# A change to a kernel

A Trainium2 kernel in Tile. Each change is traced through the code before it is run; then its result is given, and at the end why.

## The inputs

From the reference program:

~~~python
D_MODEL = 1024
BATCH = 1
SEQ = 256
DEPTH = 2
N_META = 16
DN_HEADS = 4
DN_DK = 128
DN_DV = 128
DN_KEY = DN_HEADS * DN_DK
DN_VAL = DN_HEADS * DN_DV
CONV_W = 4
CHUNK = 64
SA_HEADS = 8
SA_DH = 64
SA_W = SA_HEADS * SA_DH
IDX_HEADS = 8
IDX_DH = 64
K_MAX = 256
Q_BLOCK = 128
ROPE_THETA = 10000.0
MIX_W = DN_VAL + SA_W
N_GROUPS = 4
EXP_PER_GROUP = 8
N_EXPERTS = N_GROUPS * EXP_PER_GROUP
TOP_K_IN_GROUP = 2
D_EXPERT = 256
DEEPNORM_ALPHA = (2.0 * DEPTH) ** 0.25
DEEPNORM_BETA = (8.0 * DEPTH) ** -0.25
SPLIT_SIZES = (DN_KEY, DN_KEY, DN_VAL, DN_VAL, DN_HEADS, DN_HEADS,
               SA_W, SA_W, SA_W, IDX_HEADS * IDX_DH, IDX_DH, IDX_HEADS)
SPLIT_POINTS = tuple(int(s) for s in np.cumsum(SPLIT_SIZES)[:-1])
D_IN_PROJ = int(sum(SPLIT_SIZES))
VALUE_COLS = (2, 8)
F32 = jnp.float32
MEM_LEN = 256
NSA_HEADS = 8
NSA_GROUPS = 2
NSA_HEAD_DIM = 64
CMP_BLOCK = 32
CMP_STRIDE = 16
CMP_HIDDEN = 4 * NSA_HEAD_DIM
SEL_BLOCK = 64
N_SEL = 16
WINDOW = 512
GLA_HEADS = 4
def setup_inputs(seed=0):
    out = dict(first_inputs(seed))
    for name, value in second_inputs(seed + 1).items():
        if name != "x":
            out[name + "_2"] = value
    return out
def setup_inputs(seed=0):
    import zlib
    import numpy as np
    out = dict(_drawn_inputs(seed))
    spreads = {}
    factors = {'dn_norm_g': 5.228,
     'b_grp': 5.007,
     'b_rtr': 4.242,
     'ln_mix_2': 5.64,
     'b_merge_2': 8.0,
     'nsa_q_norm_2': 8.0,
     'nsa_k_norm_2': 8.0,
     'cmp_pe_2': 29.596,
     'gla_b_gate_2': 8.0,
     'gla_norm_2': 8.0,
     'mem_norm_2': 8.0,
     'mem_q_norm_2': 8.0,
     'mem_k_norm_2': 8.0,
     'ln_mlp_2': 3.414}
    for name, (base, spread) in spreads.items():
        noise = np.random.default_rng([zlib.crc32(name.encode()), seed]).standard_normal(out[name].shape)
        drawn = base * np.exp(spread * noise) if base else spread * noise
        out[name] = jnp.asarray(drawn.astype(out[name].dtype))
    for name, factor in factors.items():
        out[name] = (out[name] * factor).astype(out[name].dtype)
    return out
~~~

## The kernel

This version passes the check below. Parts that the changes do not touch are left out, as marked.

~~~python
from contextlib import ExitStack
import numpy as np
import concourse.bass as bass
import concourse.tile as tile
from concourse import mybir
F32 = mybir.dt.float32
FR = mybir.dt.float32r
BF = mybir.dt.bfloat16
I32 = mybir.dt.int32
AF = mybir.ActivationFunctionType
OP = mybir.AluOpType
AX = mybir.AxisListType
PSUM = bass.MemoryType.PSUM
T1 = 272
NEG = -1.0e30
ALPHA = float((2.0 * 2) ** 0.25)
CAP = 32
_SHAPES = {
    "x": (1, 256, 1024), "meta_tokens": (16, 1024),
    "w_in": (2, 1024, 4176), "conv_w": (2, 4, 1536), "a_log": (2, 4), "dt_bias": (2, 4),
    "dn_norm_g": (2, 128), "w_out": (2, 1024, 1024), "ln1_g": (2, 1024), "ln1_b": (2, 1024),
    "w_grp": (2, 1024, 4), "b_grp": (2, 4), "w_rtr": (2, 1024, 32), "b_rtr": (2, 32),
    "w1": (2, 32, 1024, 256), "w3": (2, 32, 1024, 256), "w2": (2, 32, 256, 1024),
    "ln2_g": (2, 1024), "ln2_b": (2, 1024),
    "mem_2": (1, 256, 1024), "positions_2": (1, 256), "ln_mix_2": (2, 1024),
    "w_in_2": (2, 1024, 6440), "b_merge_2": (2, 3, 1024), "nsa_q_norm_2": (2, 64),
    "nsa_k_norm_2": (2, 3, 64), "cmp_pe_2": (2, 2, 32, 64), "cmp_w1_2": (2, 2, 2048, 256),
    "cmp_w2_2": (2, 2, 256, 64), "gla_w_gate_2": (2, 16, 256), "gla_b_gate_2": (2, 256),
    "gla_norm_2": (2, 128), "mem_norm_2": (2, 1024), "mem_w_kv_2": (2, 1024, 1024),
    "mem_q_norm_2": (2, 128), "mem_k_norm_2": (2, 128), "w_branch_2": (2, 3, 512, 1024),
    "w_out_2": (2, 1024, 1024), "ln_mlp_2": (2, 1024), "w_up_2": (2, 1024, 4096),
    "w_down_2": (2, 4096, 1024),
}
def _consts():
    c = {}
    p = np.arange(128)
    c["ident"] = np.eye(128)
    rot = np.zeros((128, 128))
    for m in range(128):
        if m % 64 < 32:
            rot[m + 32, m] = -1.0
        else:
            rot[m - 32, m] = 1.0
    c["rot"] = rot
    inv = (1.0 / (np.float32(10000.0) ** (np.arange(0, 64, 2, dtype=np.float32) / np.float32(64)))).astype(np.float32)
    ang = (np.arange(T1, dtype=np.float32)[:, None] * inv[None, :]).astype(np.float32)
    ang = np.concatenate([ang] * 4, 1).astype(np.float64)
    c["cos"] = np.cos(ang).T
    c["sin"] = np.sin(ang).T
    same = (p[:, None] // 64) == (p[None, :] // 64)
    c["tc"] = ((p[:, None] <= p[None, :]) & same)
    c["same"] = same
    c["ca"] = np.broadcast_to((p < 64)[:, None], (128, 128))
    c["cb"] = np.broadcast_to((p >= 64)[:, None], (128, 128))
    c["one"] = np.ones((128, 128))
    for s in (1, 2, 4, 8, 16, 32):
        blk = (p[:, None] // (2 * s)) == (p[None, :] // (2 * s))
        c["m%d" % s] = blk & ((p[:, None] // s) % 2 == 1) & ((p[None, :] // s) % 2 == 0)
    c["tcc"] = (p[:, None] % 64) <= p[None, :64]
    key = np.arange(T1)
    c["cb0"] = np.where(key[None, :144] <= 16 + p[:, None], 0.0, NEG)
    c["cb1"] = np.where(key[None, :] <= 144 + p[:, None], 0.0, NEG)
    c["cbm"] = np.where(p[None, :] <= p[:, None], 0.0, NEG)
# ... lines 64 to 71 stand in the diff
    c["cmpm"] = ok
    c["inv"] = np.broadcast_to(np.power(np.float32(500000.0), -np.arange(8, dtype=np.float32) / np.float32(8))[None, :], (128, 8))
    c["rep"] = (p[:, None] == (p[None, :] % 16))
# ... lines 75 to 81 stand in the diff
    names, cols, off = {}, [], 0
    for k in order:
        v = c[k]
        v = np.asarray(v, np.float64).astype(np.float32)
        names[k] = (off, v.shape[1])
        cols.append(v)
        off += v.shape[1]
    cuts = (0, names[rest[0]][0], names[delta[0]][0], names[late[0]][0], off)
    return np.ascontiguousarray(np.concatenate(cols, 1)), names, cuts
class Ctx:
    pass
TOFF = (16, 144, 0)
TP = (128, 128, 16)
def build(tc, A, out, dbg=None, stop=None):
    nc = tc.nc
    es = ExitStack()
    with es:
        K = Ctx()
        K.tc, K.nc, K.A, K.dbg = tc, nc, A, dbg or (lambda *a: None)
        K.c, K.nlo, K.lo_pool, K.wq = {}, 0, 4, None
        K.const = es.enter_context(tc.tile_pool(name="const", bufs=1))
        K.keep = es.enter_context(tc.tile_pool(name="keep", bufs=1))
        K.wp = es.enter_context(tc.tile_pool(name="wring", bufs=4))
        K.ps = es.enter_context(tc.tile_pool(name="psum", bufs=1, space=PSUM))
        st1 = es.enter_context(ExitStack())
        K.keep1 = st1.enter_context(tc.tile_pool(name="keep1", bufs=1))
        K.pt = es.enter_context(tc.tile_pool(name="mem0", bufs=1, side="right"))
        K.mem = {0: mem_tiles(K, K.pt)}
        for l in range(2):
            with ExitStack() as st:
                pool = lambda n: tc.tile_pool(name="%s%d" % (n, l), bufs=1)
                K.hp = st.enter_context(pool("hid"))
                hidden(K, K.hp)
                K.sp = st.enter_context(pool("split"))
                K.p = st.enter_context(pool("mix"))
                mix = [K.p.tile([128, 8, T1], FR, name="mix%d" % i) for i in range(2)]
                if l == 0:
                    setup(K)
                else:
                    for t in range(3):
                        to_T(K, K.y[t], t)
                ring = es.enter_context(ExitStack())
                with ExitStack() as attn:
                    K.p = attn.enter_context(pool("attn"))
                    delta = attn.enter_context(ExitStack())
                    K.pd = delta.enter_context(tc.tile_pool(name="delta%d" % l, bufs=1, side="right"))
                    b1_attention(K, l, mix, {"delta": delta, "ring": ring})
                K.wx = ring.enter_context(tc.tile_pool(name="wringx%d" % l, bufs=RX, side="right"))
                with tc.tile_pool(name="lnj%d" % l, bufs=1, side="right") as K.pj:
                    b1_project(K, l, mix)
# ... lines 132 to 150 left out
        K.lo_pool = 0
        K.sp = es.enter_context(tc.tile_pool(name="splitb", bufs=1, side="right"))
        K.p2 = es.enter_context(tc.tile_pool(name="c2", bufs=1, side="right"))
        K.wq, K.nw = es.enter_context(tc.tile_pool(name="wringq", bufs=2, side="right")), 0
# ... lines 155 to 168 left out
def hidden(K, pool):
    K.hh, K.hl = (pool.tile([128, 8, T1], FR, name=n) for n in ("hh", "hl"))
def mem_tiles(K, pool):
    return pool.tile([128, 4, 256], F32, name="memk"), pool.tile([128, 2, 512], F32, name="memv")
def bank(K, tag="c"):
    return K.ps.tile([128, 512], F32, name="ps_" + tag, tag=tag, bufs=PSB[tag])
# ... lines 175 to 180 left out
def wcols(K, w, c0, n=256):
# ... lines 182 to 184 left out
def wrows(K, w, r0, nk=2):
# ... lines 186 to 188 left out
def split(K, x, shape, pool=None):
# ... lines 190 to 203 left out
def mm3(K, out, a, b, start, stop):
    PE = K.nc.tensor
    PE.matmul(out, a[0], b[0], start=start, stop=False, skip_group_check=True)
    PE.matmul(out, a[0], b[1], start=False, stop=False, skip_group_check=True)
    return PE.matmul(out, a[1], b[0], start=False, stop=stop, skip_group_check=True)
def put(K, dst, src, sl):
    K.nc.scalar.copy(dst[0][sl], src)
    K.nc.vector.tensor_tensor(dst[1][sl], src, dst[0][sl].bitcast(F32), op=OP.subtract)
def load_consts(K, pool, i, eng=None):
    _, names, cuts = _consts()
# ... lines 214 to 219 left out
def setup(K):
    nc, A = K.nc, K.A
    V, S, G, PE = nc.vector, nc.scalar, nc.gpsimd, nc.tensor
    K.y = [(K.keep if i < 2 else K.keep1).tile([128, 1024], F32, name="y%d" % i) for i in range(3)]
    K.yp = [K.keep1.tile([128, 1024], F32, name="yp%d" % i) for i in range(3)]
# ... lines 225 to 233 left out
    K.first = [wcols(K, A["w_in"][0], 512 + 256 * b) for b in range(2)]
    K.identb = K.const.tile([128, 128], BF, name="identb")
    V.tensor_copy(K.identb, c["ident"])
    K.oneb = K.const.tile([128, 128], BF, name="oneb")
    V.tensor_copy(K.oneb, c["one"])
    K.sub = K.const.tile([128, 128], BF, name="sub")
    V.tensor_copy(K.sub, c["su"])
    K.cbmb = K.const.tile([128, 128], BF, name="cbmb")
    V.tensor_copy(K.cbmb, c["cbm"])
    K.nhalf = K.const.tile([128, 1], F32, name="nhalf")
    V.memset(K.nhalf, -0.5)
    K.fcol = K.const.tile([128, 96], F32, name="fcol")
# ... lines 246 to 248 left out
    K.ad = K.const.tile([128, 2, 2, 4], F32, name="ad")
    for i, nm in enumerate(("a_log", "dt_bias")):
# ... lines 251 to 253 left out
    K.rows = K.pt.tile([68, 128], F32, name="rows", tag="ta", bufs=2)
# ... lines 255 to 260 left out
def feature_columns(K):
    V = K.nc.vector
    p = bank(K)
    K.nc.tensor.transpose(p[:, :68], K.rows, K.c["ident"][:68, :68])
    K.lcol = K.const.tile([128, 68], F32, name="lcol")
    V.tensor_copy(K.lcol, p[:, :68])
    K.dng = K.const.tile([128, 2], F32, name="dng")
    K.gcol = K.const.tile([128, 2, 2, 8], F32, name="gcol")
    for i, nm in enumerate(("ln1_g", "ln1_b")):
        K.nc.scalar.dma_start(K.gcol[:, i], K.A[nm].rearrange("l (p k) -> p l k", k=8))
    V.tensor_scalar(K.dng, K.lcol[:, 64:66], 0.5, None, op0=OP.mult)
def to_T(K, src, t):
    P, off = TP[t], TOFF[t]
    for b in range(2):
# ... lines 275 to 277 left out
            K.nc.tensor.transpose(p[:, j * P:(j + 1) * P], src[:P, k * 128:(k + 1) * 128], K.c["ident"][:P, :P])
        put(K, (K.hh, K.hl), p[:, :4 * P].rearrange("p (j q) -> p j q", q=P),
            (slice(None), slice(4 * b, 4 * b + 4), slice(off, off + P)))
def row_bank(K, k, tag):
    ps = bank(K, tag)
    for j in range(4):
        K.nc.tensor.transpose(ps[:, j * 128:(j + 1) * 128], K.lcol[:, k + j:k + j + 1].to_broadcast([128, 128]), K.c["ident"])
# ... lines 285 to 299 left out
def b1_attention(K, l, mix, st):
    nc, A, c = K.nc, K.A, K.c
    V, S, G, PE = nc.vector, nc.scalar, nc.gpsimd, nc.tensor
    p = K.p
    h2 = (K.hh, K.hl)
    w = A["w_in"][l]
    ident = c["ident"]
    tiles = (0, 1, 2) if l == 0 else (0, 1)
    def ws(wt, c0):
        wa = split(K, wt[:, :, c0:c0 + 128], (8, 128))
        ps = bank(K, "d")
# ... lines 311 to 313 left out
    def conv(nm, o, tag, *more):
        x = p.tile([128, 4, T1], F32, name=nm + "T", tag=tag)
# ... lines 316 to 366 left out
        K.ea = K.const.tile([128, 2, 4], F32, name="ea")
# ... lines 368 to 370 left out
    V.tensor_scalar(beta, beta, 0.5, 0.5, op0=OP.mult, op1=OP.add)
# ... lines 372 to 378 left out
    V.tensor_scalar(s_, e, 2.0, None, op0=OP.add)
    V.reciprocal(s_, s_)
    V.tensor_tensor(s_, s_, e, op=OP.mult)
    V.tensor_tensor(s2, s_, s_, op=OP.mult)
# ... lines 383 to 385 left out
    V.scalar_tensor_tensor(pl, pl, 2.0, s_, op0=OP.add, op1=OP.mult)
    V.tensor_scalar(z, z, 0.0, None, op0=OP.max)
    V.tensor_tensor(z, z, pl, op=OP.add)
# ... lines 389 to 417 left out
    K.wb = st["ring"].enter_context(K.tc.tile_pool(name="wringb%d" % l, bufs=RB, side="right"))
    pa = K.pa = st["delta"].enter_context(K.tc.tile_pool(name="attr%d" % l, bufs=1, side="right"))
    def rope(ps, dst, scale=None):
# ... lines 421 to 430 left out
        G.tensor_tensor(dst, dst, t2, op=OP.add)
    K.router = router_weights(K, l, K.hp)
# ... lines 433 to 443 left out
    def indexer():
        for t in (0, 1):
            nk = TOFF[t] + 128
            acc = p.tile([128, T1], F32, name="iacc", tag="cvt", bufs=2)
            for h in range(8):
                b0 = 64 * (h % 2)
                ps = bank(K)
                PE.matmul(ps[:, :nk], iqT[b0:b0 + 64, h // 2, TOFF[t]:TOFF[t] + 128], ikT[b0:b0 + 64, :nk],
# ... lines 452 to 465 left out
    def heads():
        for x, o in ((skT, 2568), (sqT, 2056)):
            for b in range(2):
                wt = wcols(K, w, o + 256 * b)
                for j in range(2):
                    rope(ws(wt, j * 128), x[:, 2 * b + j, :], 0.125 if x is sqT else None)
                    yield
        for b in range(2):
            wt = wcols(K, w, 3080 + 256 * b)
            for j in range(2):
                ps = ws(wt, j * 128)
                raw = p.tile([128, T1], F32, name="rraw", bufs=2)
                S.copy(raw, ps)
                pt = bank(K)
                for t in range(3):
                    PE.transpose(pt[:TP[t], t * 128:(t + 1) * 128], raw[:, TOFF[t]:TOFF[t] + TP[t]], ident)
                ci = 2 * b + j
                for t in range(3):
                    S.copy(vtok[t][:TP[t], ci * 128:(ci + 1) * 128], pt[:TP[t], t * 128:(t + 1) * 128])
                yield
    weave(heads(), indexer(), 1, 2)
    K.w13, K.turn = ([], [], []), 0
    K.memg = mem_kv(K, l, K.wb)
# ... lines 489 to 495 left out
    K.proj = Project(K, l, mix)
# ... lines 497 to 503 left out
def b1_sparse_meta(K, sqT, skT, VB, mix):
    nc, c, p = K.nc, K.c, K.p
    V, S, G, PE = nc.vector, nc.scalar, nc.gpsimd, nc.tensor
    ident = c["ident"][:16, :16]
    st = p.tile([16, 3, 8], F32, name="smst")
    pr = p.tile([16, 8, 16], F32, name="smpr")
    for par in range(2):
        ps = bank(K, "d")
        b0 = 64 * par
        PE.matmul(ps[:16, 0:64], K.identb[:16, :16], K.cbmb[:16, None, :16].to_broadcast([16, 4, 16]), start=True, stop=False,
                  skip_group_check=True)
        for hh in range(4):
            PE.matmul(ps[:16, hh * 16:hh * 16 + 16], sqT[b0:b0 + 64, hh, 0:16], skT[b0:b0 + 64, hh, 0:16],
                      start=False, stop=True, skip_group_check=True)
        pc3 = ps[:16, 0:64].rearrange("p (h n) -> p h n", n=16)
        mx = st[:, 0].rearrange("p (h a) -> p a h", a=2)[:, par]
        V.reduce_max(mx, pc3, axis=AX.X)
        V.tensor_tensor(pr.rearrange("p (h a) n -> p a h n", a=2)[:, par], pc3, mx[:, :, None].to_broadcast([16, 4, 16]),
                        op=OP.subtract)
    S.activation(pr, pr, AF.Exp)
    V.reduce_sum(st[:, 1], pr, axis=AX.X)
# ... lines 525 to 529 left out
    po = bank(K, "o")
    PE.matmul(po[:16], pT, VB.rearrange("p h d -> p (h d)"), start=True, stop=True)
    osa = K.pa.tile([16, 8, 64], F32, name="smo", tag="osa")
    V.tensor_tensor(osa, po[:16].rearrange("p (h d) -> p h d", d=64), st[:, 2, :, None].to_broadcast([16, 8, 64]), op=OP.mult)
# ... lines 534 to 536 left out
    put(K, mix, pt[:, :64].rearrange("p (j q) -> p j q", q=16), (slice(None), slice(4, 8), slice(0, 16)))
def b1_sparse(K, t, sqT, skT, vtok, VB, bias, mix):
    nc, c, p = K.nc, K.c, K.p
    V, S, G, PE = nc.vector, nc.scalar, nc.gpsimd, nc.tensor
    ident = c["ident"]
# ... lines 542 to 544 left out
    po = bank(K, "o")
    st = p.tile([128, 3, 8], F32, name="sst", bufs=2)
    pm = K.pa.tile([128, 8, 16], F32, name="prm")
    for hp in range(4):
        ps = [bank(K, "d"), bank(K, "p")]
        for a in range(2):
            b0 = 64 * a
            PE.matmul(ps[a][:, :nk], sqT[b0:b0 + 64, hp, off:off + 128], skT[b0:b0 + 64, hp, :nk], start=True, stop=False)
# ... lines 553 to 555 left out
        for a in range(2):
            h = 2 * hp + a
            V.reduce_max(st[:, 0, h:h + 1], ps[a][:, :nk], axis=AX.X, negate=True)
# ... lines 559 to 570 left out
        for j in range(nj):
            for a in range(2):
                o = (a * nj + j) * 128
                PE.matmul(po[64 * a:64 * a + 64, hp * 128:hp * 128 + 128], vtok[j][:, (2 * hp + a) * 64:(2 * hp + a) * 64 + 64],
                          pT[:, o:o + 128], start=(hp == 0 and j == 0), stop=False, skip_group_check=True)
# ... lines 576 to 581 left out
    for hp in range(4):
        PE.matmul(po[:, hp * 128:hp * 128 + 128], VB[:, 2 * hp:2 * hp + 2, :].rearrange("p h d -> p (h d)"), pmT,
                  start=False, stop=True, skip_group_check=True)
    pb = bank(K)
    for hp in range(4):
        for a in range(2):
            h = 2 * hp + a
            PE.matmul(pb[64 * a:64 * a + 64, hp * 128:hp * 128 + 128], st[:, 2, h:h + 1].to_broadcast([128, 64]), ident,
                      start=(hp == 0), stop=True, skip_group_check=True)
    o = K.pa.tile([128, 4, 128], F32, name="osa", tag="osa")
    S.copy(o, v3(pb, 128))
    V.tensor_tensor(o, v3(po, 128), o, op=OP.mult)
    put(K, mix, o, (slice(None), slice(4, 8), slice(off, off + 128)))
    yield
def router_weights(K, l, p):
    nc, A = K.nc, K.A
    V, S, G, PE = nc.vector, nc.scalar, nc.gpsimd, nc.tensor
# ... lines 599 to 611 left out
    put(K, wrs, wr, slice(None))
    return wrs, br
class Project:
    def __init__(self, K, l, mix):
        self.K, self.l, self.mix = K, l, mix
# ... lines 617 to 626 left out
    def tile(self, t, k):
        P, off = TP[t], TOFF[t]
        u = self.unit(k)
        for hf in range(2):
            mm3(self.K, self.pd[t][hf][:P], [m[:, k, off:off + P] for m in self.mix], [x[:, hf * 512:(hf + 1) * 512] for x in u],
                k == 0, k == 7)
    def first(self):
        K = self.K
        self.pd = {1: [bank(K, "d") for _ in range(2)], 0: [bank(K) for _ in range(2)]}
# ... lines 636 to 644 left out
    def meta(self, pm, mixm, k):
        wt, kk = self.raw[k]
        for j in range(4):
            self.K.nc.tensor.matmul(pm[32 * j:32 * j + 16, 0:256], mixm[:, k, :], wt[:, kk, j * 256:(j + 1) * 256],
                                    start=(k == 0), stop=(k == 7), skip_group_check=True)
def b1_project(K, l, mix):
    nc, A = K.nc, K.A
    V, S, G, PE = nc.vector, nc.scalar, nc.gpsimd, nc.tensor
    ident = K.c["ident"]
# ... lines 654 to 656 left out
    def norm(t, halves):
# ... lines 658 to 662 left out
        norm_stats(K, K.y[t], P, ss, [K.pj.tile([128, 1024], BF, name="lnj%d" % t)])
        for hf in range(2):
            sl = (slice(0, P), slice(hf * 512, (hf + 1) * 512))
# ... lines 666 to 668 left out
    def logits(t):
        P, off = TP[t], TOFF[t]
        pr = bank(K, "d")
        for k in range(8):
            last = mm3(K, pr[:36, :P], [x[:, k, :] for x in wrs], [x[:, k, off:off + P] for x in (K.hh, K.hl)], k == 0, k == 7)
# ... lines 674 to 680 left out
    if l == 0:
        pm = bank(K, "d")
        mixm = K.pt.tile([128, 8, 16], F32, name="mixm", tag="ta", bufs=2)
        for i in range(2):
            ks = slice(4 * i, 4 * i + 4)
# ... lines 686 to 698 left out
    if pm is not None:
        m = [K.pt.tile([16, 512], F32, name="metap", tag="ta", bufs=2) for _ in range(2)]
# ... lines 701 to 719 left out
def norm_stats(K, y, P, ss, junk, at=0):
    nc = K.nc
    V, S, G = nc.vector, nc.scalar, nc.gpsimd
# ... lines 723 to 725 left out
    for i, j in enumerate(junk):
# ... lines 727 to 732 left out
class Route:
    def __init__(self, K, l):
        self.K, self.l = K, l
# ... lines 736 to 738 left out
        def tile(n, shape, dt=F32):
            return p.tile(shape, dt, name=n, tag=n, bufs=1)
# ... lines 741 to 746 left out
        G = K.nc.gpsimd
# ... lines 748 to 755 left out
    def choose(self, t):
        K, nc = self.K, self.K.nc
        V = nc.vector
        P, lg, (ma, r8, p8, mb, rq, s8, x8, _) = self.parts(t)
        V.max(ma, lg[:, 32:40])
        V.memset(ma[:, 1:8], -BIG)
        V.match_replace(out=r8, in_to_replace=ma, in_values=lg[:, 32:40], imm_value=BIG)
# ... lines 763 to 765 left out
        V.reduce_sum(p8, pd.rearrange("p g e -> p e g"), axis=AX.X)
        V.max(mb, p8)
        V.memset(mb[:, 2:8], -BIG)
        V.match_replace(out=rq, in_to_replace=mb, in_values=p8, imm_value=BIG)
        V.tensor_scalar(s8, rq, BIG, None, op0=OP.is_equal)
# ... lines 771 to 773 left out
    def rank(self, t):
        K, nc, P = self.K, self.K.nc, TP[t]
        V, PE = nc.vector, nc.tensor
        pk = bank(K)
        done = self.seq[:self.seq.index(t)]
        for i, u in enumerate(done):
# ... lines 780 to 782 left out
    def gates(self, t):
        K, nc = self.K, self.K.nc
        V, S = nc.vector, nc.scalar
        P, lg, (ma, r8, p8, mb, rq, s8, x8, _) = self.parts(t)
# ... lines 787 to 790 left out
        V.scalar_tensor_tensor(p8, rq, BIG, p8, op0=OP.is_equal, op1=OP.mult, accum_out=x8[:, 3:4])
# ... lines 792 to 797 left out
class Delta:
    def __init__(self, K, l, t, kT, qT, vT, rr, beta, g):
        self.__dict__.update(K=K, l=l, t=t, kT=kT, qT=qT, vT=vT, rr=rr, beta=beta, g=g)
    TAGS = {"Z": "D", "kbg": "D", "Tm": "DK", "kd": "DK", "vb": "LT"}
    def t3(self, name):
        K, P = self.K, TP[self.t]
        w = 128 if name in ("kd", "kbg", "vb", "qd", "Ux") else min(P, 64)
        return K.pd.tile([128, 4, w], F32, name="%s_%d" % (name, self.t),
                        tag="%s_%d" % (self.TAGS.get(name, name), self.t))
    def pre(self):
        K, l, t, kT, qT, vT, rr, beta, g = (getattr(self, a) for a in ("K", "l", "t", "kT", "qT", "vT", "rr", "beta", "g"))
        nc, c, p = K.nc, K.c, K.pd
        V, S, G, PE = nc.vector, nc.scalar, nc.gpsimd, nc.tensor
        P, off = TP[t], TOFF[t]
        ident = c["ident"][:P, :P]
        sl = slice(off, off + P)
        t3 = self.t3
        W = min(P, 64)
        ch = self.ch = [slice(i, i + W) for i in range(0, P, W)]
        def v3(ps):
            return ps[:P, :4 * W].rearrange("p (h i) -> p h i", i=W)
        def f3(ps):
            return ps[:, :4 * P].rearrange("p (h i) -> p h i", i=P)
        one = c["one"]
# ... lines 822 to 846 left out
        def mm4(lhsT, rhs):
            ps = bank(K)
            for h in range(4):
                for r in ch:
                    PE.matmul(ps[r, h * W:(h + 1) * W], lhsT(r, h), rhs(r, h), start=True, stop=True, skip_group_check=True)
            return v3(ps)
# ... lines 853 to 878 left out
        AT = self.AT = t3("AT")
        ps = bank(K)
        pv = ps[:P, :8 * W].rearrange("p (h a i) -> p h a i", h=4, a=2)
        for h in range(4):
            for r in ch:
                PE.matmul(pv[r, h], kq[:, h, 0, r], kq[:, h, :, r], start=True, stop=True, skip_group_check=True)
        V.tensor_tensor(LT[:P], pv[:, :, 0, :], DK[:P], op=OP.mult)
        V.tensor_tensor(AT[:P], pv[:, :, 1, :], D[:P], op=OP.mult)
# ... lines 887 to 897 left out
            G.tensor_tensor(Tm[r], c["ident"][r, None, r].to_broadcast([W, 4, W]), Z[r], op=OP.subtract)
# ... lines 899 to 917 left out
        ps = bank(K)
# ... lines 919 to 928 left out
        ps = bank(K)
# ... lines 930 to 946 left out
    def run(self, state, zs, mix, want_o):
        K, l, t = self.K, self.l, self.t
        nc, c, p = K.nc, K.c, K.pd
        V, S, G, PE = nc.vector, nc.scalar, nc.gpsimd, nc.tensor
        P, off = TP[t], TOFF[t]
        ident = c["ident"][:P, :P]
        sl = slice(off, off + P)
        kd, u, AT, ex = self.kd, self.u, self.AT, self.ex
# ... lines 955 to 958 left out
        po = bank(K, "p") if want_o else None
# ... lines 960 to 966 left out
        else:
            wT, qd = self.wT, self.qd
            for n in range(2):
                rs = slice(64 * n, 64 * n + 64)
# ... lines 971 to 973 left out
                V.tensor_tensor(u[rs], u[rs], d3(ps[rs]), op=OP.subtract)
                yield
                for h in range(4):
                    PE.matmul(po[rs, h * 128:(h + 1) * 128], qd[:, h, rs], state[:, h, :], start=(h == 0), stop=False,
                              skip_group_check=True)
# ... lines 979 to 981 left out
                for h in range(4):
                    PE.matmul(ps[:, h * 128:(h + 1) * 128], kd[rs, h, :], u[rs, h, :], start=True, stop=True)
# ... lines 984 to 990 left out
        for h in range(4):
            for r in self.ch:
                PE.matmul(po[r, h * 128:(h + 1) * 128], AT[r, h, :], u[r, h, :], start=(P == 16), stop=True,
                          skip_group_check=True)
        st = p.tile([128, 4], F32, name="dnst", bufs=2)
        on = p.tile([128, 4, 128], F32, name="don", tag="don")
        S.activation(on[:P], d3(po[:P]), AF.Square)
        V.reduce_sum(st[:P], on[:P], axis=AX.X)
# ... lines 999 to 1001 left out
        V.tensor_tensor(on[:P], d3(po[:P]), st[:P, :, None].to_broadcast([P, 4, 128]), op=OP.mult)
# ... lines 1003 to 1008 left out
        ml = (slice(None), slice(0, 4), sl)
        S.copy(mix[0][ml], m)
        G.tensor_tensor(mix[1][ml], m, mix[0][ml].bitcast(F32), op=OP.subtract)
# ... lines 1012 to 1030 left out
def b1_moe(K, l):
    nc, A, c, p, R = K.nc, K.A, K.c, K.p, K.R
    V, S, G, PE = nc.vector, nc.scalar, nc.gpsimd, nc.tensor
    y = K.y
    tiles = (0, 1, 2) if l == 0 else (0, 1)
    nt, seq, rk, gate = R.nt, R.seq, R.rk, R.gate
    ident = c["ident"]
# ... lines 1038 to 1056 left out
        ps = bank(K)
# ... lines 1058 to 1069 left out
    def gather(oh):
        hg = K.pe.tile([128, 8, 128], F32, name="hg")
        for kk in range(2):
            ps = bank(K)
            for ts in ((2,), (1, 0)) if nt == 3 else ((1, 0),):
                for k in range(4 * kk, 4 * kk + 4):
                    for t in ts:
                        P = TP[t]
                        PE.matmul(ps[:, (k % 4) * 128:(k % 4) * 128 + 128], K.yp[t][:P, k * 128:(k + 1) * 128],
                                  oh[:P, t, :], start=(k == 4 * kk and t == ts[0] and t == (2 if nt == 3 else 1)),
                                  stop=(t == 0), skip_group_check=True)
# ... lines 1081 to 1083 left out
    def up(hg, wts):
        pu = bank(K, "d")
        for i in range(2):
            for k in range(8):
                for j in range(4):
                    PE.matmul(pu[j * 32:j * 32 + 32, i * 256:i * 256 + 256], hg[:, k, j * 32:j * 32 + 32], wts[i][j][:, k, :],
                              start=(k == 0 and i == 0), stop=(k == 7), skip_group_check=True)
# ... lines 1091 to 1094 left out
        V.tensor_tensor(hd.rearrange("p j f -> p f j"), v3(th, 2), v3(pu[:, 256:512], 2), op=OP.mult)
        return hd
    def down(th, w2t):
        ps = bank(K)
# ... lines 1099 to 1103 left out
        for hf in range(2):
            ps = bank(K, "d")
            for j in range(2):
                for q in range(4):
                    PE.matmul(ps[q * 32:q * 32 + 32, :], hid[:, j, q * 32:q * 32 + 32],
                              w2t[q][:, j, hf * 512:(hf + 1) * 512], start=(j == 0), stop=(j == 1), skip_group_check=True)
# ... lines 1110 to 1127 left out
    rows = [slice(0, 128), slice(0, 128), slice(32, 48)]
    acc = [K.pf.tile([128, 1024], F32, name="yacc%d" % t) if t < 2 else y[2][rows[2]] for t in tiles]
    def init():
        for hf in range(2):
            sl = slice(hf * 512, (hf + 1) * 512)
# ... lines 1133 to 1157 left out
    for i, nm in enumerate(("ln2_g", "ln2_b")):
        nc.sync.dma_start(gb[:, i], row_ap(A[nm], l))
    pk = bank(K)
    for i, t in enumerate(seq):
        PE.matmul(pk[0:1, 0:32], K.oneb[:TP[t], 0:1], R.selb[:TP[t], t, :], start=(i == 0), stop=(i == nt - 1))
    mxc = R.m[0:1, 0, 0:1]
    V.reduce_max(mxc, pk[0:1, 0:32], axis=AX.X)
    ovf = p.tile([1, 1], I32, name="ovf")
    V.tensor_scalar(ovf, mxc, float(CAP), None, op0=OP.is_gt)
# ... lines 1167 to 1170 left out
    for t in tiles:
        P, rw = TP[t], rows[t]
        norm_stats(K, acc[t], P, ss[rw, t], [K.pt.tile([128, 1024], BF, name="lnsq", tag="ta", bufs=2)[rw]], rows[t].start)
        for hf in range(2):
            sl = slice(hf * 512, (hf + 1) * 512)
# ... lines 1176 to 1178 left out
def moe_overflow(K, l, ovf, acc, rows, tiles, gain):
# ... lines 1180 to 1182 left out
    with tc.If(n > 0):
# ... lines 1184 to 1194 left out
        with tc.For_i(0, 32, 1) as e:
# ... lines 1196 to 1202 left out
            for t in tiles:
# ... lines 1204 to 1207 left out
                for i, wt in enumerate((w1t, w3t)):
# ... lines 1209 to 1226 left out
def setup2(K):
# ... lines 1228 to 1235 left out
    for gi, grp in enumerate(groups):
# ... lines 1237 to 1255 left out
def setup2_rest(K):
# ... lines 1257 to 1259 left out
    K.cmpb = K.p2.tile([128, 2, 16], BF, name="cmpbb")
# ... lines 1261 to 1266 left out
    pi_ = K.p2.tile([128, 3], I32, name="posi")
# ... lines 1268 to 1282 left out
    for cc in (c1, c2, c3):
        V.scalar_tensor_tensor(ang, kk, -cc, ang, op0=OP.mult, op1=OP.add)
# ... lines 1285 to 1292 left out
    V.tensor_copy(K.cmpb, c["cmpb"].rearrange("p (t n) -> p t n", n=16))
def rms_T(K, src, gain, dst):
    nc, p = K.nc, K.p
    V, S, G, PE = nc.vector, nc.scalar, nc.gpsimd, nc.tensor
    for t in range(2):
# ... lines 1298 to 1304 left out
        tok = slice(t * 128, (t + 1) * 128)
# ... lines 1306 to 1332 left out
def v3(x, d):
    return x.rearrange("p (h d) -> p h d", d=d)
def weave(a, b, na, nb):
    done = [False, False]
    i = 0
    while not all(done):
        for j, (g, n) in enumerate(((a, na), (b, nb))):
            for _ in range(n if not done[1 - j] else 1):
# ... lines 1341 to 1345 left out
def as_gen(K, src, w, c0, sink, early=False):
    ps = [bank(K, "d") for _ in range(2)]
# ... lines 1348 to 1381 left out
def ws(K, wt):
    wa = split(K, wt, (8, 128))
    ps = bank(K, "d")
    for k in range(8):
        mm3(K, ps[:, 0:256], [x[:, k, :] for x in wa], [x[:, k, 0:256] for x in (K.hh, K.hl)], k == 0, k == 7)
    return ps[:, 0:256]
def to_feat(K, on, tag="c"):
# ... lines 1389 to 1391 left out
    return v3(pt, 128)
def mem_norm(K, ps, sc):
# ... lines 1394 to 1396 left out
    nc.scalar.activation(sq, v3(ps, 128), AF.Square)
    nc.vector.reduce_sum(st, sq, axis=AX.X)
# ... lines 1399 to 1401 left out
    nc.vector.tensor_tensor(sq, v3(ps, 128), st[:, :, None].to_broadcast([128, 4, 128]), op=OP.mult)
# ... lines 1403 to 1454 left out
def run(*gens):
    for g in gens:
        for _ in g:
# ... lines 1458 to 1461 left out
def b2_mix(K, l):
# ... lines 1463 to 1466 left out
    rms_T(K, K.y[:2], K.lcol[:, 32 + 8 * l:40 + 8 * l], (K.hh, K.hl))
# ... lines 1468 to 1471 left out
    E.bT, E.GQ, E.GK, E.kd = (m8[0][:, i] for i in range(4))
    E.qe, E.kdt = m8[1][:, 0], m8[1][:, 1]
    E.gv = (m8[1][:, 2], m8[1][:, 3])
# ... lines 1475 to 1484 left out
def mem_chain(K, l, E):
# ... lines 1486 to 1491 left out
    yield from as_gen(K, (K.hh, K.hl), A["w_in_2"][l], 2856, sink, True)
    yield
    mqT = p.tile([128, 4, 256], F32, name="mqT", tag="mq")
# ... lines 1495 to 1500 left out
    dn = [p.tile([128, 4], F32, name="mdn", bufs=2) for _ in range(2)]
    po = [bank(K, "o"), bank(K, "p")]
    def score(t, h2):
# ... lines 1504 to 1508 left out
        V.reduce_max(mx, ps.rearrange("p (a n) -> p a n", a=2), axis=AX.X)
# ... lines 1510 to 1515 left out
    def finish(t, h2, pr):
# ... lines 1517 to 1519 left out
        for a in range(2):
            h = 2 * h2 + a
            for j in range(2):
                PE.matmul(po[t][:, h * 128:(h + 1) * 128], pT[:, 2 * a + j, :], memv[:, j, h * 128:(h + 1) * 128],
                          start=(j == 0), stop=(j == 1))
        if h2 == 1:
            V.reciprocal(dn[t], dn[t])
            on = p.tile([128, 4, 128], F32, name="mon", tag="td", bufs=2)
            V.tensor_tensor(on, v3(po[t], 128), dn[t][:, :, None].to_broadcast([128, 4, 128]), op=OP.mult)
# ... lines 1529 to 1539 left out
    yield
    for t in range(2):
        put(K, oT, to_feat(K, outs[t]), (slice(None), slice(None), slice(t * 128, (t + 1) * 128)))
    K.dbg("oT2_%d" % l, oT[0].bitcast(F32))
def gla_proj(K, l, E):
    nc, A, c, p = K.nc, K.A, K.c, K.p
    V, S, G, PE = nc.vector, nc.scalar, nc.gpsimd, nc.tensor
    w = A["w_in_2"][l]
    E.wgs = p.tile([128, 8, 16], F32, name="wsm3")
    nc.scalar.dma_start(E.wgs, w.rearrange("(k p) n -> p k n", p=128)[:, :, 2840:2856])
    E.wg = p.tile([16, 256], F32, name="wg", tag="wg")
    nc.scalar.dma_start(E.wg, A["gla_w_gate_2"][l])
    E.bg = p.tile([1, 256], F32, name="bg")
    nc.scalar.dma_start(E.bg, A["gla_b_gate_2"][l:l + 1, :])
    yield from ws_gen(K, w, 1304, 2, lambda j, ps: S.mul(E.GQ[:, j * 256:(j + 1) * 256], ps, 0.125))
    yield from ws_gen(K, w, 1560, 2, lambda j, ps: S.copy(E.GK[:, j * 256:(j + 1) * 256], ps))
    wa = split(K, E.wgs, (8, 16))
    ps = bank(K, "d")
    for k in range(8):
        mm3(K, ps[:16, 0:256], [x[:, k, :] for x in wa], [x[:, k, 0:256] for x in (K.hh, K.hl)], k == 0, k == 7)
    E.glT = p.tile([16, 256], F32, name="glT")
    V.tensor_copy(E.glT, ps[:16, 0:256])
    yield
    yield from as_gen(K, (K.hh, K.hl), w, 1816, lambda t, ps: S.copy(E.gv[t], ps))
    def sink(j, ps):
        th = p.tile([128, 256], F32, name="gth", tag="te", bufs=2)
        S.activation(th, ps, AF.Tanh, scale=0.5)
        V.scalar_tensor_tensor(E.grs[:, j, :], th, 1.0, ps, op0=OP.add, op1=OP.mult)
    yield from ws_gen(K, w, 2328, 4, sink)
def gla_chain(K, l, E):
    nc, A, c, p = K.nc, K.A, K.c, K.p
    V, S, G, PE = nc.vector, nc.scalar, nc.gpsimd, nc.tensor
    ident, one = c["ident"], c["one"]
    bT, GQ, GK, kd, qe, kdt, gv = E.bT, E.GQ, E.GK, E.kd, E.qe, E.kdt, E.gv
    pa = bank(K)
    for t in range(2):
        PE.matmul(pa[:, t * 256:(t + 1) * 256], E.glT[:, t * 128:(t + 1) * 128], E.wg, start=True, stop=False)
        PE.matmul(pa[:, t * 256:(t + 1) * 256], one[0:1, :], E.bg, start=False, stop=True)
    la = p.tile([128, 512], F32, name="la", tag="tb", bufs=2)
    ea = K.pt.tile([128, 512], F32, name="garg", tag="ta", bufs=2)
    V.tensor_copy(la, pa)
    V.scalar_tensor_tensor(ea, la, -1.0, la, op0=OP.mult, op1=OP.min)
    S.activation(ea, ea, AF.Exp)
    S.activation(ea, ea, AF.Ln, bias=one[:, 0:1])
    V.scalar_tensor_tensor(la, la, 0.0, ea, op0=OP.min, op1=OP.subtract)
    yield
    pb = bank(K)
    for pr in range(2):
        for t in range(2):
            PE.matmul(pb[:, pr * 256 + t * 128:pr * 256 + t * 128 + 128], la[:, t * 256 + pr * 128:t * 256 + pr * 128 + 128],
# ... lines 1590 to 1605 stand in the diff
        X = p.tile([128, 512], F32, name="gX", tag="tb", bufs=2)
        def v(x):
            return x.rearrange("p (n a s) -> p n a s", a=2, s=s)
        ref = v(bT)[:, :, 0, s - 1:s].to_broadcast([128, n, s])
# ... lines 1610 to 1635 stand in the diff
    S.activation(qe, bT, AF.Exp)
    G.tensor_tensor(qe, qe, GQ, op=OP.mult)
    S.copy(kdt.rearrange("p (j q) -> p j q", q=128), to_feat(K, kd))
    yield
    oT = E.oT1 = branch_out(K, l, 1)
    Sn = [None]
    for n in range(3):
        t, rs = n // 2, slice(64 * (n % 2), 64 * (n % 2) + 64)
        ps = bank(K)
        for pr in range(2):
            PE.matmul(ps[:, pr * 256:(pr + 1) * 256], kdt[rs, pr * 256 + t * 128:pr * 256 + t * 128 + 128],
                      gv[t][rs, pr * 256:(pr + 1) * 256], start=True, stop=True)
        new = (kd, GK, bT)[n].rearrange("p (a b) -> p a b", a=2)
        G.memset(new, 0.0)
        for pr in range(2):
            for hh in range(2):
                hr = slice(64 * hh, 64 * hh + 64)
                d = new[hr, pr, hh * 128:hh * 128 + 128]
                src = ps[hr, pr * 256 + hh * 128:pr * 256 + hh * 128 + 128]
                if n == 0:
                    V.tensor_copy(d, src)
                else:
                    V.scalar_tensor_tensor(d, Sn[n][hr, pr, hh * 128:hh * 128 + 128], el[hr, pr * 4 + n:pr * 4 + n + 1], src,
                                           op0=OP.mult, op1=OP.add)
        Sn.append(new)
        yield
    ons = []
# ... lines 1663 to 1670 stand in the diff
                for pr in range(2):
                    PE.matmul(po[rs, pr * 256:(pr + 1) * 256], qe[:, pr * 256 + n * 64:pr * 256 + n * 64 + 64], Sn[n][:, pr, :],
                              start=False, stop=True, skip_group_check=True)
        on = p.tile([128, 4, 128], F32, name="gon", tag="td", bufs=2)
        st = p.tile([128, 4], F32, name="gst", bufs=2)
        S.activation(on, v3(po, 128), AF.Square)
        V.reduce_sum(st, on, axis=AX.X)
        rstd_heads(K, st, 128, 4, 128)
        V.tensor_tensor(on, v3(po, 128), st[:, :, None].to_broadcast([128, 4, 128]), op=OP.mult)
        ons.append(on)
        yield
    for t in range(2):
        m = K.pt.tile([128, 4, 128], F32, name="gom", tag="ta", bufs=2)
        tok = slice(t * 128, (t + 1) * 128)
        V.scalar_tensor_tensor(m, to_feat(K, ons[t].rearrange("p h d -> p (h d)")), K.f2["gla_norm_2"][:, l:l + 1],
                               E.grs[:, :, tok], op0=OP.mult, op1=OP.mult)
        S.copy(oT[0][:, :, tok], m)
        G.tensor_tensor(oT[1][:, :, tok], m, oT[0][:, :, tok].bitcast(F32), op=OP.subtract)
        yield
    K.dbg("oT1_%d" % l, oT[0].bitcast(F32))
def nsa_proj(K, l, E):
    nc, A, c, p = K.nc, K.A, K.c, K.p
    V, S, G, PE = nc.vector, nc.scalar, nc.gpsimd, nc.tensor
    w = A["w_in_2"][l]
    wsm = p.tile([128, 8, 24], F32, name="wsm2")
    nc.scalar.dma_start(wsm, w.rearrange("(k p) n -> p k n", p=128)[:, :, 1280:1304])
    w2c = E.w2c = p.tile([128, 2, 2, 64], F32, name="w2c")
    nc.scalar.dma_start(w2c.rearrange("p v e d -> p (v e) d"), A["cmp_w2_2"][l].rearrange("v (e p) d -> p (v e) d", p=128))
    qT = E.qT = p.tile([128, 4, 256], F32, name="nqT", tag="x4", bufs=2)
    kT = E.kT = p.tile([128, 4, 256], F32, name="nkT")
    vv = E.vv = [p.tile([128, 2, 128], F32, name="nvv%d" % t) for t in range(2)]
    gq = K.qkg[:, l]
    qs, ks = {}, {}
    pe = K.f2["cmp_pe_2"]
    raws = []
    def csink(kv, ps):
        R = p.tile([128, 2, 128], F32, name="R", tag="R")
        for g in range(2):
            for par in range(2):
                src = ps[g * 64:g * 64 + 64].rearrange("p (u a) -> p a u", a=2)[:, par, :]
                if g == par:
                    V.tensor_copy(R[par * 64:par * 64 + 64, g, :], src)
                else:
                    S.copy(R[par * 64:par * 64 + 64, g, :], src)
        raw = p.tile([128, 16, 32], F32, name="raw", tag="tc", bufs=2)
        G.memset(raw[:, :, 30:32], 0.0)
        Rv = R.rearrange("p g (m c) -> p c g m", c=8)
        o = (2 * l + kv) * 16
        for hf in range(2):
            V.tensor_tensor(raw[:, 8 * hf:8 * hf + 8, 0:30].rearrange("p c (g n) -> p c g n", g=2), Rv[:, :, :, hf:hf + 15],
                            pe[:, o + 8 * hf:o + 8 * hf + 8, None, None].to_broadcast([128, 8, 2, 15]), op=OP.add)
        raws.append(raw)
    def qsink(t, ps):
# ... lines 1724 to 1726 left out
        S.activation(sq, v3(ps, 64), AF.Square)
        V.reduce_sum(ss, sq, axis=AX.X)
        rstd_heads(K, ss, 128, 8, 64)
        V.tensor_scalar(ss, ss, 0.125, None, op0=OP.mult)
        V.tensor_tensor(qk, v3(ps, 64), gq[:, 3:4, :].to_broadcast([128, 8, 64]), op=OP.mult)
# ... lines 1732 to 1734 left out
    def ksink(t, ps):
# ... lines 1736 to 1741 left out
        V.reduce_sum(ss, sq[:, 0:4], axis=AX.X)
# ... lines 1743 to 1751 left out
    yield from as_gen(K, (K.hh, K.hl), w, 0, qsink)
    hps = p.tile([128, 2, 256], F32, name="hps", tag="hps")
    for kv in range(2):
# ... lines 1755 to 1760 left out
        for i in range(4):
            for j in range(4):
                PE.matmul(ps[32 * j:32 * j + 32, 0:256], raws[kv][:, 4 * j + i, :], w1c[j // 2][:, 4 * (j % 2) + i, :],
                          start=(i == 0), stop=(i == 3), skip_group_check=True)
# ... lines 1765 to 1768 left out
    for k in range(8):
        mm3(K, ps[:24, 0:256], [x[:, k, :] for x in wa], [x[:, k, 0:256] for x in (K.hh, K.hl)], k == 0, k == 7)
# ... lines 1771 to 1773 left out
    yield from as_gen(K, (K.hh, K.hl), w, 768, ksink)
    E.hps, E.ks, E.qs = hps, ks, qs
def nsa_tail(K, l, E):
# ... lines 1777 to 1790 left out
    for kv in range(2):
        for ec in range(2):
            PE.matmul(ph[:, (kv * 2 + ec) * 32:(kv * 2 + ec) * 32 + 32], hps[:, kv, ec * 128:(ec + 1) * 128], c["sel4"],
# ... lines 1794 to 1819 left out
    V.reduce_sum(kss[:15], kcs[:15], axis=AX.X)
# ... lines 1821 to 1838 left out
    V.tensor_tensor(VB, v3(pt, 64), c["hm"][:, :, None].to_broadcast([128, 8, 64]), op=OP.mult)
    yield
def nsa_chain(K, l, E):
# ... lines 1842 to 1846 left out
    def out(t):
        put(K, oT, to_feat(K, ons[t]), (slice(None), slice(None), slice(t * 128, (t + 1) * 128)))
    for t in range(2):
        nk = 128 * (t + 1)
        tok = slice(t * 128, (t + 1) * 128)
# ... lines 1852 to 1854 left out
        for par in range(2):
            ps = bank(K)
            b0 = 64 * par
            PE.matmul(ps[:, 0:64], K.identb, K.cmpb[:, t:t + 1, :].to_broadcast([128, 4, 16]), start=True, stop=False,
                      skip_group_check=True)
            for hh in range(4):
                PE.matmul(ps[:, hh * 16:hh * 16 + 15], qT[b0:b0 + 64, hh, tok], kcT[b0:b0 + 64, hh // 2, :],
                          start=False, stop=True, skip_group_check=True)
            pc3 = ps[:, 0:64].rearrange("p (h n) -> p h n", n=16)
            mcp = mc.rearrange("p (h a) -> p a h", a=2)[:, par]
            V.reduce_max(mcp, pc3, axis=AX.X)
            V.tensor_tensor(Pc.rearrange("p (h a) n -> p a h n", a=2)[:, par], pc3,
                            mcp[:, :, None].to_broadcast([128, 4, 16]), op=OP.subtract)
        S.activation(Pc, Pc, AF.Exp)
        V.tensor_tensor(Pc, Pc, c["cmpm"][:, None, t * 16:t * 16 + 16].to_broadcast([128, 8, 16]), op=OP.mult)
        V.reduce_sum(dn[:, 0, :], Pc, axis=AX.X)
# ... lines 1871 to 1873 left out
        po = [bank(K, "o"), bank(K, "p")]
        def score(h):
            b0 = 64 * (h % 2)
            g = h // 4
            ps = bank(K)
            for a in range(2):
                PE.matmul(ps[:, a * nk:(a + 1) * nk], qT[b0:b0 + 64, h // 2, tok], kT[b0:b0 + 64, 2 * a + g, 0:nk],
                          start=(a == 0), stop=False, skip_group_check=True)
            for a in range(2):
                PE.matmul(ps[:, a * nk + nk - 128:(a + 1) * nk], K.identb, K.cbmb, start=False, stop=True, skip_group_check=True)
            ps3 = ps[:, 0:2 * nk].rearrange("p (a n) -> p a n", a=2)
            mx = p.tile([128, 2], F32, name="nmx", bufs=2)
            V.reduce_max(mx, ps3, axis=AX.X)
# ... lines 1887 to 1892 left out
        def finish(h, pr):
# ... lines 1894 to 1902 left out
            for a in range(2):
                for j in range(t + 1):
                    PE.matmul(po[a][:, h * 64:(h + 1) * 64], pT[:, a * nk + j * 128:a * nk + (j + 1) * 128],
# ... lines 1906 to 1926 left out
        for a, src in enumerate((pc, po[0], po[1])):
            V.tensor_tensor(v3(o2 if a else on, 64), v3(src, 64), dn[:, a, :, None].to_broadcast([128, 8, 64]), op=OP.mult)
# ... lines 1929 to 1967 left out
def b2_out(K, l, E):
    nc, A = K.nc, K.A
    po = [bank(K, t) for t in "ddop"]
    for t in token_major(K, A["w_out_2"][l], 4, E.m2, po):
        for hf in range(2):
            ysl = K.y[t][:, hf * 512:(hf + 1) * 512]
            nc.vector.scalar_tensor_tensor(ysl, po[2 * t + hf], 0.5, ysl, op0=OP.mult, op1=OP.add)
# ... lines 1975 to 1992 left out
def b2_mlp(K, l, out):
    nc, A, c, p = K.nc, K.A, K.c, K.p
    V, S, G, PE = nc.vector, nc.scalar, nc.gpsimd, nc.tensor
    rms_T(K, K.y[:2], K.f2["ln_mlp_2"][:, 8 * l:8 * l + 8], (K.hh, K.hl))
# ... lines 1997 to 2028 left out
~~~

## The check

Each version is built for the chip and then run in the instruction-level simulator with its race detector on. The run must end, and the outputs must be finite and agree with the reference within bounds. A version can fail by a data race, a semaphore race, a deadlock, NaN or inf, wrong values, a read of memory that it has not written, or a refusal by the build. The simulator fills memory that was never written with NaN and refuses most reads of bytes that still belong to an earlier tile. Tile gives a tile its slot at its first write; tiles of one tag take their slots in the order in which the code first writes them, while other ready work may be reordered; a deadlock over slots is found when the kernel is built.

## Change 1, to the kernel above

~~~diff
--- before.py
+++ after.py
@@ -64,8 +64,9 @@
     c["su"] = (p[:, None] < p[None, :])
     c["iota"] = np.broadcast_to(np.where(np.arange(32) < CAP, np.arange(32) - 1000.0, 1.0e6)[None, :], (128, 32))
     for s in (1, 2, 4, 8, 16, 32):
-        c["mt%d" % s] = c["m%d" % s].T
+        c["mt%d" % s] = c["m%d" % s].T[p % 64, :64]
         c["m%d" % s] = c["m%d" % s][p % 64, :64]
+    c["mt0"] = c["ident"][p % 64, :64]
     n = np.arange(16)
     ok = np.concatenate([(31 + 16 * n[None, :] <= t * 128 + p[:, None]) & (n[None, :] < 15) for t in range(2)], 1)
     c["cmpb"] = np.where(ok, 0.0, NEG)
@@ -75,7 +76,7 @@
     c["hm"] = (p[:, None] // 16) == np.arange(8)[None, :]
     c["sel4"] = (p[:, None] % 32) == np.arange(32)[None, :]
     common = ("ident", "tc", "one", "cbm", "inv", "su", "iota", "rep", "hm")
-    late = ("mt1", "mt2", "mt4", "mt8", "mt16", "mt32", "cmpb", "cmpm", "sel4")
+    late = ("mt0", "mt1", "mt2", "mt4", "mt8", "mt16", "mt32", "cmpb", "cmpm", "sel4")
     delta = ("same", "ca", "cb", "m1", "m2", "m4", "m8", "m16", "m32", "tcc")
     rest = [k for k in c if k not in common + delta + late]
     order = list(common) + rest + list(delta) + list(late)
@@ -1590,16 +1591,16 @@
                       c["tc"], start=True, stop=True)
     V.tensor_scalar(bT, pb, 1.0 / 16, None, op0=OP.mult)
     yield
-    AT = p.tile([128, 2, 4, 128], F32, name="gAT", tag="mq")
-    def pairs(x, y_, t, par):
+    AT = p.tile([128, 8, 64], F32, name="gAT", tag="mq")
+    def blocks(x, y_):
         ps = bank(K)
-        b0 = 64 * par
-        for hh in range(2):
-            o = hh * 256 + t * 128
-            PE.matmul(ps[:, hh * 128:(hh + 1) * 128], x[b0:b0 + 64, o:o + 128], y_[b0:b0 + 64, o:o + 128], start=True, stop=True)
-        return ps[:, 0:256].rearrange("p (h i) -> p h i", i=128)
-    def heads(t, par):
-        return AT[:, t].rearrange("p (h a) i -> p a h i", a=2)[:, par]
+        for t in range(2):
+            for hh in range(2):
+                for par, cc in ((0, 0), (1, 1), (0, 1), (1, 0)):
+                    b0, i, o = 64 * par, t * 4 + 2 * hh + par, hh * 256 + t * 128 + cc * 64
+                    PE.matmul(ps[64 * cc:64 * cc + 64, i * 64:(i + 1) * 64], x[b0:b0 + 64, o:o + 64], y_[b0:b0 + 64, o:o + 64],
+                              start=True, stop=True, skip_group_check=True)
+        return v3(ps, 64)
     def prep(s):
         n = 512 // (2 * s)
         ar = K.pt.tile([128, 512], F32, name="garg", tag="ta", bufs=2)
@@ -1610,26 +1611,23 @@
         V.tensor_tensor(v(ar)[:, :, 0, :], ref, v(bT)[:, :, 0, :], op=OP.subtract)
         V.tensor_tensor(v(ar)[:, :, 1, :], v(bT)[:, :, 1, :], ref, op=OP.subtract)
         S.activation(ar, ar, AF.Exp)
-        G.tensor_tensor(v(X)[:, :, 0, :], v(GK)[:, :, 0, :], v(ar)[:, :, 0, :], op=OP.mult)
+        V.tensor_tensor(v(X)[:, :, 0, :], v(GK)[:, :, 0, :], v(ar)[:, :, 0, :], op=OP.mult)
         V.tensor_tensor(v(X)[:, :, 1, :], v(GQ)[:, :, 1, :], v(ar)[:, :, 1, :], op=OP.mult)
         return X
     def ch(x):
         return x.rearrange("p (n s) -> p n s", s=64)
     X = prep(1)
-    for t in range(2):
-        for par in range(2):
-            V.tensor_tensor(heads(t, par), pairs(GK, GQ, t, par), ident[:, None, :].to_broadcast([128, 2, 128]), op=OP.mult)
-        yield
+    V.tensor_tensor(AT, blocks(GK, GQ), c["mt0"][:, None, :].to_broadcast([128, 8, 64]), op=OP.mult)
+    yield
+    yield
     V.tensor_tensor(ch(kd), ch(bT)[:, :, 63:64].to_broadcast([128, 8, 64]), ch(bT), op=OP.subtract)
     S.activation(kd, kd, AF.Exp)
     G.tensor_tensor(kd, kd, GK, op=OP.mult)
     for s in (1, 2, 4, 8, 16, 32):
         nxt = prep(2 * s) if s < 32 else None
-        for t in range(2):
-            for par in range(2):
-                V.copy_predicated(heads(t, par), c["mt%d" % s].bitcast(I32)[:, None, :].to_broadcast([128, 2, 128]),
-                                  pairs(X, X, t, par))
-            yield
+        V.copy_predicated(AT, c["mt%d" % s].bitcast(I32)[:, None, :].to_broadcast([128, 8, 64]), blocks(X, X))
+        yield
+        yield
         X = nxt
     el = p.tile([128, 8], F32, name="gel")
     S.activation(el, ch(bT)[:, :, 63], AF.Exp)
@@ -1663,8 +1661,9 @@
     for t in range(2):
         po = bank(K, "op"[t])
         for h in range(4):
-            PE.matmul(po[:, h * 128:(h + 1) * 128], AT[:, t, h, :], gv[t][:, h * 128:(h + 1) * 128],
-                      start=(h == 0), stop=False, skip_group_check=True)
+            for rs in (slice(0, 64), slice(64, 128)):
+                PE.matmul(po[rs, h * 128:(h + 1) * 128], AT[rs, 4 * t + h, :], gv[t][rs, h * 128:(h + 1) * 128],
+                          start=(h == 0), stop=False, skip_group_check=True)
         for n in (2 * t, 2 * t + 1):
             if n:
                 rs = slice(64 * (n % 2), 64 * (n % 2) + 64)
~~~

### Trace

1. The diff, hunk by hunk.
- Constants: `mt1`..`mt32` shrink from [128,128] to [128,64] through `.T[p % 64, :64]`; new `mt0` is `ident[p % 64, :64]`.
- `late`: `mt0` is put first.
- `AT` goes from [128,2,4,128] to [128,8,64], tag "mq"; `pairs` and `heads` give way to `blocks`, 16 matmuls of K=64, M=64, N=64 into one `bank(K)`, tag "c".
- `prep`: the `GK` product moves from GpSimd to VectorE; one `tensor_tensor` and six `copy_predicated` now cover all of `AT`.
- Output: each head's matmul into `po` (tags "o", "p") splits into partition halves `rs`.

2. Constants. `c["mt%d"]` is taken from the full `m` before the next line cuts `m`, so the transpose is 128×128. With 2s ≤ 64 the pattern repeats per 64-block, and row p % 64 of the first block equals the diagonal block of either chunk. `cuts` uses `names[late[0]][0]`, now the offset of `mt0`, which is first in that section. `mt0` is added to `c` before `rest` is formed and is excluded from it by `late`. The section shrinks: 768 columns become 448. The body of `load_consts` is left out.

3. Space. `AT` falls from 4096 to 2048 bytes a partition; tag "mq" keeps 4096 through `mqT`. `blocks` fills 8 × 64 = 512 fp32 columns, exactly one bank. PSUM tiles of tag "c" drawn in this stretch fall from 28 to 7.

4. Indices in `blocks`. Column layout of `GK`, `GQ`, `X` is pr*256 + token, with the two heads of a pair on partitions 0:64 and 64:128. `i = t*4 + 2*hh + par` is 4t + h with h = 2hh + par, which matches the old `(h a)` view and the reader's `AT[rs, 4 * t + h, :]`. The last `o` is 256 + 128 + 64 = 448, ending at 512. All 16 combinations of (cc, i) are written, so `v3(ps, 64)` holds no unwritten element. Every matmul has `start=True, stop=True`; nothing accumulates, so cleared bits cost nothing. The values are the diagonal 64-blocks of the old products, and the old off-diagonal blocks were zeroed by `ident` and never selected.

5. The matmuls of t=0, hh=0, in issue order.
- (par 0, cc 0): operands on partitions 0:64, output 0:64, columns 0:64.
- (1, 1): operands 64:128, output 64:128, columns 64:128.
- (0, 1): operands 0:64, output 64:128, columns 0:64.
- (1, 0): operands 64:128, output 0:64, columns 64:128.
- hh=1 begins with (0, 0): operands 0:64, output 0:64, columns 128:192.

The last group, t=1, hh=1, repeats this on columns 384:512.

6. Do two row tiles meet in one bank and quadrant? The Trainium skill, "TensorE: Matmul & The Clock Gate", states that the row tile follows the operands' start partition and the column tile the output's, and that matmuls on distinct row groups run concurrently, a few nanoseconds apart. The first and second matmul differ in row tile and in quadrants (0-1 against 2-3), which is harmless. The second, from row tile 64, and the third, from row tile 0, both write quadrants 2-3 of the same bank, back to back. The fourth, row tile 64, and the fifth, row tile 0, both write quadrants 0-1; so do the first and the fourth. The order of the tuple separates only every other neighbouring pair.

7. Is anything between them? The Trainium skill, "PSUM — Partial Sum Buffer", states that two TensorE writes from different row tiles of one tiling mode into one bank and quadrant collide, that disjoint columns give no protection, and that software must synchronise them. Tile gives two TensorE instructions queue order only, so no wait arises between these. Start in program order does not keep the second matmul from being in flight when the third starts. The third is on row group 0:64 and the second on 64:128, so no weight conflict with the second holds it back. The removed `pairs` took one `bank(K)` per `par`, so each bank saw one row tile; that separation goes with it. `skip_group_check=True` adds no wait. This is an unordered PSUM bank conflict, first met in `blocks(GK, GQ)` of layer 0 of the second block, and again in each of the six `blocks(X, X)`.

8. Output matmuls. `rs` 0:64 has operands on 0:64 and output on 0:64; `rs` 64:128 has both on 64:128. Quadrants 0-1 only ever see row tile 0 and quadrants 2-3 only row tile 64, so these pairs stay apart. For h = 0 both halves carry `start=True`, each clearing its own two quadrants; h = 1..3 find clear bits and overwrite. The later `qe` matmuls, K=128, add on set bits over all 512 columns; for n = 0 they are skipped by `if n`. They use all array rows, a different tile size from the K=64 matmuls before them; whether that change of tiling needs a wait, the Trainium skill does not say. The sums equal the old ones, since only zero blocks were dropped.

9. VectorE operands. `V.tensor_tensor(AT, blocks(...), c["mt0"]...)` has one PSUM input and one SBUF input. `copy_predicated` has mask and destination in SBUF from partition 0 and data in PSUM, all shaped [128,8,64]; the mask's 1.0 is non-zero as I32. `AT` is written whole by the first instruction before any predicated copy. The moved `GK` product reads `GK` and `ar`, both SBUF from partition 0, and writes the a=0 half of `X`; its neighbour writes the a=1 half. Both are legal and tracked by Tile.

10. Slots. `X` keeps `bufs=2`: `prep(2*s)` writes the next while `blocks(X, X)` reads the current, and `la` is released after the `pb` matmuls. The doubled `yield` keeps two yields per stage, so the interleaving with other generators is unchanged. Each `blocks` tile has one VectorE reader directly after it, which frees the bank; no cycle over slots appears.

11. Weighing. Constants, shapes, indices, accumulation flags and slots close, so the arithmetic matches the earlier version. The one fault is in steps 6 and 7: matmuls from row tiles 0 and 64 write the same quadrants of one bank with only queue order between them, in every call of `blocks`. It lies in the code on every schedule and precedes any use of `AT`. A refusal at build is conceivable but rests on no printed line. The forecast is a data race in the form of a PSUM bank conflict.

Verdict before the run: it fails with a data race (chance of passing: 33 in 100).

### Result

The version failed with a data race.

~~~text
PsumBankConflict: PSUM bank conflict (core 0): PE WRITE(ps_c_10516) and the earlier PE WRITE(ps_c_10516) both use PSUM bank 2, partitions 64-95, and nothing orders them: the earlier instruction is PE instruction #5895 and engine PE is only synchronized with PE instructions through #5861. PSUM collision: two Tensor Engine matmuls from different row tiles (stationary operands at SBUF partitions 64 and 0, tiling mode 64x64) write the same PSUM bank quadrant (partitions 64-127 and 64-127) without ordering. The PE array runs different row tiles of one tiling mode concurrently; on trn2 this is NRT error 1004 (PSUM_COLLISION) at 4 or more fp32 columns per matmul and silently wrong sums at 1-2 columns.
Prior Instruction I-10518 :  PE Matmult out=[dt.float32@ps_c_10516_set+32832:[[512, 64], [1, 64]]] in=[dt.float32@G0_9876_set+131648:[[2048, 64], [1, 64]], dt.float32@G0_9876_set+132160:[[2048, 64], [1, 64]]] start_tensor_calc=True stop_tensor_calc=True tile_size=(64, 64) tile_position=(64, 64) 
Current Instruction I-10519 :  PE Matmult out=[dt.float32@ps_c_10516_set+32768:[[512, 64], [1, 64]]] in=[dt.float32@G0_9876_set+576:[[2048, 64], [1, 64]], dt.float32@G0_9876_set+1088:[[2048, 64], [1, 64]]] start_tensor_calc=True stop_tensor_calc=True tile_size=(64, 64) tile_position=(0, 64) 
~~~

## Trying a fix

Steps 5 to 7 found this fault. I-10518 at tile position (64, 64) is the tuple's (1, 1), and I-10519 at (0, 64) is its (0, 1); both write ps_c_10516, partitions 64-127. A repair has to give each `par` its own `bank(K)`.

~~~diff
--- before.py
+++ after.py
@@ -1593,13 +1593,15 @@
     yield
     AT = p.tile([128, 8, 64], F32, name="gAT", tag="mq")
-    def blocks(x, y_):
+    def blocks(x, y_, par):
         ps = bank(K)
         for t in range(2):
             for hh in range(2):
-                for par, cc in ((0, 0), (1, 1), (0, 1), (1, 0)):
-                    b0, i, o = 64 * par, t * 4 + 2 * hh + par, hh * 256 + t * 128 + cc * 64
+                for cc in range(2):
+                    b0, i, o = 64 * par, t * 2 + hh, hh * 256 + t * 128 + cc * 64
                     PE.matmul(ps[64 * cc:64 * cc + 64, i * 64:(i + 1) * 64], x[b0:b0 + 64, o:o + 64], y_[b0:b0 + 64, o:o + 64],
                               start=True, stop=True, skip_group_check=True)
-        return v3(ps, 64)
+        return v3(ps[:, 0:256], 64)
+    def heads(par):
+        return AT.rearrange("p (n a) i -> p a n i", a=2)[:, par]
     def prep(s):
         n = 512 // (2 * s)
@@ -1618,7 +1620,7 @@
         return x.rearrange("p (n s) -> p n s", s=64)
     X = prep(1)
-    V.tensor_tensor(AT, blocks(GK, GQ), c["mt0"][:, None, :].to_broadcast([128, 8, 64]), op=OP.mult)
-    yield
-    yield
+    for par in range(2):
+        V.tensor_tensor(heads(par), blocks(GK, GQ, par), c["mt0"][:, None, :].to_broadcast([128, 4, 64]), op=OP.mult)
+        yield
     V.tensor_tensor(ch(kd), ch(bT)[:, :, 63:64].to_broadcast([128, 8, 64]), ch(bT), op=OP.subtract)
     S.activation(kd, kd, AF.Exp)
@@ -1626,7 +1628,7 @@
     for s in (1, 2, 4, 8, 16, 32):
         nxt = prep(2 * s) if s < 32 else None
-        V.copy_predicated(AT, c["mt%d" % s].bitcast(I32)[:, None, :].to_broadcast([128, 8, 64]), blocks(X, X))
-        yield
-        yield
+        for par in range(2):
+            V.copy_predicated(heads(par), c["mt%d" % s].bitcast(I32)[:, None, :].to_broadcast([128, 4, 64]), blocks(X, X, par))
+            yield
         X = nxt
     el = p.tile([128, 8], F32, name="gel")
~~~

Each bank now takes matmuls of one row tile only, and its VectorE reader comes before the slot is reused. Head 2*(2t+hh)+par of `AT` meets column block 2t+hh, so the indices agree. Tag "c" draws 14 tiles here against 28 before the change, one per yield. The remaining risk is a fault the first one hid, chiefly the step from K=64 to K=128 matmuls in `po`; `Delta.run` makes the reverse step in the passing version, so it weighs little. Chance of passing: 84 in 100.

The patched version passed the check.

The run confirms that the patched version passes the check; it was not run on a chip. The patch cures the fault: each tile that `blocks` draws sees one row tile, in every call. The sentence that a repair "has to" give each `par` its own bank is too strict: a wait between the two row tiles would also meet the rule. The patch gives up part of the merging, with two VectorE instructions a stage where the change had one and the original four. The step from K=64 to K=128 matmuls in `po` passed too, but no run tested that hunk alone.

## Why change 1 failed

The rule that decides the case stands in the message and in the Trainium skill, "PSUM — Partial Sum Buffer": matmuls from different row tiles of one tiling mode must not write one bank and quadrant unordered, even at disjoint columns. Before the change, `pairs` drew its own bank for each `par`. A chip would be harmed: each matmul writes 64 fp32 columns, and both sources give error 1004 from 4 columns up.

The trace in hindsight. Steps 6 and 7 decided it. Step 2 miscounts: "The section shrinks: 768 columns become 448" covers the masks alone; with `cmpb`, `cmpm` and `sel4` at 32 columns each, the section goes from 864 to 544. Step 8 leaves open the change from the K=64 `AT` matmuls to the K=128 `qe` matmuls in `po`. Both remain in the patched version, so the checker accepts them; the chip's behaviour is unsettled. Step 7's "layer 0" rests on left-out call order, and the conflicts it expects in the six `blocks(X, X)` calls were not reported by the failing run. The doubt about a build refusal is settled: the kernel built.

To carry over. When a change packs matmuls whose operands start at different partitions (K=64 halves here) into one PSUM tile, list row tile and output quadrants per matmul. Two row tiles of one tiling mode writing the same quadrant need separate banks, or a wait or an explicit drain, whatever their columns.
